# A change to a kernel

A Trainium2 kernel in raw Bass. Each change is traced through the code before it is run; then its result is given, and at the end why.

## The inputs

From the reference program:

~~~python
D_MODEL = 1024
BATCH = 1
SEQ = 512
DEPTH = 2
HEAD_DIM = 64
ROPE_THETA = 10000.0
Q_BLOCK = 128
A_HEADS = 8
A_KV_HEADS = 2
A_WINDOW = 128
B_HEADS = 4
IDX_HEADS = 4
IDX_DIM = 64
IDX_TOPK_MAX = 256
IDX_W_SCALE = (IDX_HEADS * IDX_DIM) ** -0.5
C_HEADS = 4
C_NOPE = 64
C_ROPE = 32
C_V = 64
C_Q_RANK = 256
C_KV_RANK = 128
A_Q = A_HEADS * HEAD_DIM
A_KV = A_KV_HEADS * HEAD_DIM
B_Q = B_HEADS * HEAD_DIM
B_KV = HEAD_DIM
IDX_Q = IDX_HEADS * IDX_DIM
IN_SPLITS = (A_Q, A_KV, A_KV, B_Q, B_KV, B_KV, IDX_Q, IDX_DIM, IDX_HEADS, C_Q_RANK, C_KV_RANK, C_ROPE)
IN_COLS = A_Q + 2 * A_KV + B_Q + 2 * B_KV + IDX_Q + IDX_DIM + IDX_HEADS + C_Q_RANK + C_KV_RANK + C_ROPE
MIX_WIDTH = A_HEADS * HEAD_DIM + B_HEADS * HEAD_DIM + C_HEADS * C_V
N_EXPERTS = 16
N_GROUPS = 4
EXPERTS_PER_GROUP = N_EXPERTS // N_GROUPS
TOP_K = 2
D_EXPERT = 256
DEEPNORM_ALPHA = (2 * DEPTH) ** 0.25
DEEPNORM_BETA = (8 * DEPTH) ** -0.25
LN_EPS = 1e-5
RMS_EPS = 1e-6
N_A_LAYERS = DEPTH // 2
def setup_inputs(seed=0):
    out = dict(first_inputs(seed))
    for name, value in second_inputs(seed + 1).items():
        if name != "x":
            out[name + "_2"] = value
    return out
def setup_inputs(seed=0):
    import zlib
    import numpy as np
    out = dict(_drawn_inputs(seed))
    spreads = {}
    factors = {'attn_sinks': 6.903, 'c_q_norm_g': 8.0, 'c_kv_norm_g': 8.0}
    for name, (base, spread) in spreads.items():
        noise = np.random.default_rng([zlib.crc32(name.encode()), seed]).standard_normal(out[name].shape)
        drawn = base * np.exp(spread * noise) if base else spread * noise
        out[name] = __import__('jax').numpy.asarray(drawn.astype(out[name].dtype))
    for name, factor in factors.items():
        out[name] = (out[name] * factor).astype(out[name].dtype)
    return out
~~~

## The kernel

This version passes the check below. Parts that the changes do not touch are left out, as marked.

~~~python
from contextlib import ExitStack
import numpy as np
import concourse.bass as bass
from concourse import mybir
F32, F32R, I32 = mybir.dt.float32, mybir.dt.float32r, mybir.dt.int32
ALU = mybir.AluOpType
ACT = mybir.ActivationFunctionType
AX = mybir.AxisListType
P, T, D, L = 128, 512, 1024, 2
KD = D // P
NT = T // P
HD = 64
# ... lines 13 to 16 left out
RING = 2
SLOT = 12 * P + 32
# ... lines 19 to 33 left out
W_FULL, W_KR, W_VA, W_VB, W_UP, W_DOWN = KD * P, KD * 64, KD * P, KD * 68, 12 * P, GK * P
FIRST = [("head", 8), ("head", 9), ("head", 10), ("vb", 0), ("c", 0), ("c", 1), ("c", 2), ("kr", 0), ("va", 0), ("head", 4),
# ... lines 36 to 41 left out
def build_program(nc, a, out):
    keys_dram = [nc.dram_tensor(f"keys_scratch_{n}", (P, KD * T), F32R, kind="Internal").ap() for n in ("hi", "lo")]
    with ExitStack() as ctx:
# ... lines 45 to 57 left out
        xs_hi = sb("xs_hi", [P, KD, T], F32R)
        at_xs_lo = cursor[0]
        xs_lo = sb("xs_lo", [P, KD, T], F32R)
# ... lines 61 to 63 left out
        w_hi = sb("w_hi", [P, RING, SLOT], F32R)
        at_w_lo = cursor[0]
        w_lo = sb("w_lo", [P, RING, SLOT], F32R)
# ... lines 67 to 77 left out
        ngain = sb("ngain", [P, 13, KD])
# ... lines 79 to 160 left out
        yd = sb("y_dilated", [P, KD, T])
# ... lines 162 to 165 left out
        FOUR_HI = [w2_hi[:, 0, :], w2_hi[:, 1, :], w_hi[:, 0, 0:W_FULL], w_hi[:, 1, 0:W_FULL]]
        FOUR_LO = [w2_lo[:, 0, :], w2_lo[:, 1, :], w_lo[:, 0, 0:W_FULL], w_lo[:, 1, 0:W_FULL]]
        FOUR_BANKS = (0, 1, 5, 6, 7, 4)
        AHEAD = [[F_SIZE[FIRST[q][0]] for q in range(4)], [W_FULL] * 4]
        ps = ctx.enter_context(nc.psum_tensor("ps", [P, 8, T], F32))
        STAT, RB, MB, CENTRE = 2, 3, 4, 0
        sem = lambda name: ctx.enter_context(nc.semaphore(name))
# ... lines 173 to 180 left out
        tile_ready, xs_hi_done, xs_ready = sem("tile_ready"), sem("xs_hi_done"), sem("xs_ready")
# ... lines 182 to 228 left out
        NORM = {n: 6 + i for i, n in enumerate(
            ["ffn0", "ffn0_out", "pool", "pool_out", "ffn1", "ffn1_out", "ffn2", "ffn2_out",
             "dilated", "dilated_out", "ffn3", "ffn3_out"])}
        SQ = {n: 8 * (i - 6) + 32 for n, i in NORM.items()}
        PAIRED = {"pool": (5, 6), "dilated": (4, 5)}
        X_NEW = {"pool": 0, "ffn1": 8, "ffn2": 16, "dilated": 24, "ffn3": 32}
        GAIN = {"ffn0": 0, "ffn0_out": 1, "pool": 2, "pool_out": 3, "ffn1": 4, "ffn1_out": 5, "ffn2": 6,
# ... lines 236 to 295 left out
        def _(sp):
# ... lines 297 to 299 left out
            for s in range(2):
                half = slice(s * KD // 2, (s + 1) * KD // 2)
                sp.dma_start(x[:, half, :].rearrange("p k t -> p (k t)"),
                             a["xT"][:, half.start * T:half.stop * T]).then_inc(x_landed[s], 16)
# ... lines 304 to 309 left out
            for l in range(L):
                j = l * JL
                def first_weights(i):
                    kind, n = FIRST[i]
# ... lines 314 to 406 left out
        def _(pool):
# ... lines 408 to 412 left out
            def add_up(n0, values=None):
                for m in range(1, KD - 2 if values is None else KD - 1):
                    hold(pool, sq_ready, n0 + m + 1)
# ... lines 416 to 421 left out
            for l in range(L):
                ahead = 4 if l > 0 else 2
                pool.wait_ge(w_split, RING + 2 * l * JL + ahead)
                for i in range(ahead, 18):
                    jp, s_, n = l * JL + i // 2, i % 2, F_SIZE[FIRST[i][0]]
                    pool.wait_ge(w_hi_done, 2 * jp + s_ + 1)
                    nc.gpsimd.tensor_tensor(w_lo[:, s_, 0:n], stage[:, s_, 0:n], w_hi[:, s_, 0:n].bitcast(F32), ALU.subtract)\
# ... lines 429 to 447 left out
            add_up(SQ["ffn0"])
            hold(pool, place_free, L + 1)
            pool.dma_start(dcol[:, :], a["dcol"]).then_inc(pos_landed, 16)
            pool.dma_start(sum1[:, :].bitcast(I32).rearrange("p (a t) -> p a t", a=1), a["pos"].partition_broadcast(P)).then_inc(pos_landed, 16)
            for name in ("ffn0_out", "pool", "pool_out", "ffn1", "ffn1_out", "ffn2"):
                add_up(SQ[name])
            for i, ms in enumerate(KEY_TILES):
                hold(pool, hk_split, ms[-1] + 1)
                for half, ahead, d in ((hs_hi, w2_hi, keys_dram[0]), (hs_lo, w2_lo, keys_dram[1])):
                    src = flat(ahead)[:, 0:3 * T] if i == 0 else flat(half)[:, (GK - KD + ms[0]) * T:(GK - KD + ms[-1] + 1) * T]
# ... lines 458 to 460 left out
            add_up(SQ["ffn2_out"])
# ... lines 462 to 464 left out
            add_up(SQ["dilated"])
            hold(pool, place_free, L + 3)
            pool.dma_start(flat(mask_d), a["mask_d"]).then_inc(mask_landed, 16)
            for name in ("dilated_out", "ffn3", "ffn3_out"):
                add_up(SQ[name])
        @block.tensor
        def _(pe):
            def three(o, lh, ll, rh, rl_, start, stop):
                pe.matmul(o, lh, rh, start=start, stop=False)
                pe.matmul(o, lh, rl_, start=False, stop=False)
                return pe.matmul(o, ll, rh, start=False, stop=stop)
# ... lines 476 to 487 stand in the diff
                                     xs_hi[:, k, :], xs_lo[:, k, :], k == 0, k == KD - 1)
                        if k == KD - 1:
                            last.then_inc(acc_full, 1)
            def first_four(jp, ap, fill, M3=P, meanwhile=None):
                pe.wait_ge(w_split, 2 * (jp + 1) + 2 + RING)
                for b in range(2):
                    pe.wait_ge(acc_free[b], ap + 1)
# ... lines 495 to 500 stand in the diff
                        last = three(ps[0:M, FOUR_BANKS[q], :], FOUR_HI[q][:, at], FOUR_LO[q][:, at],
                                     xs_hi[:, k, :], xs_lo[:, k, :], k == 0, k == KD - 1)
                        if k == KD - 1:
                            last.then_inc(acc_full, 1)
            def job(jp, s, ap, b, hi, lo, K=KD, M=P, waits=None, before=None, order=None, bank=None):
                begin(jp, s, ap, b)
                b = b if bank is None else bank
                for i, k in enumerate(order or range(K)):
# ... lines 509 to 512 left out
                    last = three(ps[0:M, b, :], w_hi[:, s, k * M:k * M + M], w_lo[:, s, k * M:k * M + M],
                                 hi[:, k, :], lo[:, k, :], i == 0, i == K - 1)
# ... lines 515 to 520 left out
            def stats(n, tables):
                pe.wait_ge(stat_in, n + 1)
                for i, t in enumerate(tables):
# ... lines 524 to 527 left out
            def layer_sums(n, n0):
                at = [slice(q * P, q * P + P) for q in range(NT)]
                pe.wait_ge(sq_used, n0 + KD + 1)
# ... lines 531 to 536 left out
                pe.wait_ge(sq_ready, n0 + KD)
# ... lines 538 to 552 left out
            def norm_sums(n0):
                for m in (None, KD - 2, KD - 1):
                    if m is None:
                        pe.wait_ge(sq_used, n0 + KD)
                    else:
                        pe.wait_ge(sq_ready, n0 + m + 1)
# ... lines 559 to 565 left out
            def keep_clock(n, b=7, w=NT):
                for _ in range(n):
                    pe.matmul(ps[:, b, 0:w * P], ident[:, :], ident[:, :].unsqueeze(1).to_broadcast([P, w, P]), start=True, stop=True)
            def with_stats(n0, tile_job, n=None):
                for m in range(KD):
                    tile_job(m)
                if n is None:
                    norm_sums(n0)
                else:
                    layer_sums(n, n0)
# ... lines 576 to 581 left out
            def spread(n, banks):
                pe.wait_ge(rstd_ready, n + 1)
                for i, b in enumerate(banks):
# ... lines 585 to 678 left out
            def moe(l, c):
# ... lines 680 to 694 left out
                for k in range(KD):
# ... lines 696 to 701 left out
                    for i, t in [(i, t) for t in range(NT) for i in range(4)] if k == 0 else [(i, t) for i in range(4) for t in range(NT)]:
                        if k == 0 and i == 0:
                            pe.wait_ge(sel_ready, l * NT + t + 1)
                        s0, n, half = parts_x[i]
# ... lines 706 to 786 left out
            for l in range(L):
# ... lines 788 to 800 left out
                if l == 0:
                    for s in range(2):
                        job(j, s, c, s, xs_hi, xs_lo, waits=(xs_ready, 0))
                else:
                    first_four(j, c, 2 * l, M3=68)
                for i in range(2 if l == 0 else 4, 17):
                    late = {2: 2, 3: 2}.get(i // 2, 0) if l > 0 else 0
                    job(j + i // 2, i % 2, c + i // 2 - late, i % 2, xs_hi, xs_lo, M={"kr": 64, "vb": 68}.get(FIRST[i][0], P),
                        bank=FOUR_BANKS[i] if l > 0 and i < 6 else None)
# ... lines 810 to 822 left out
                for i in range(4):
                    pe.wait_ge(acc_free[(i + 1) % 2], c + 8 + (i + 1) // 2 + 1)
                    for k in range(2):
# ... lines 826 to 828 left out
                        last = three(ps[:, (i + 1) % 2, :], w_hi[:, 1, m:m + P], w_lo[:, 1, m:m + P],
# ... lines 830 to 832 left out
                for i in range(2):
                    pe.wait_ge(acc_free[(i + 1) % 2], c + 10 + (i + 1) // 2 + 1)
                    m = 8 * P + i * P
                    three(ps[:, (i + 1) % 2, :], w_hi[:, 1, m:m + P], w_lo[:, 1, m:m + P],
                          cs_hi[:, 2, :], cs_lo[:, 2, :], True, True).then_inc(acc_full, 1)
                for i in range(2):
                    pe.wait_ge(acc_free[(i + 1) % 2], c + 11 + (i + 1) // 2 + 1)
                    for t in (2 * i, 2 * i + 1):
                        last = three(ps[:, (i + 1) % 2, 256 * (t % 2):256 * (t % 2) + 256],
                                     cs_hi[:, 2, t * P:t * P + P], cs_lo[:, 2, t * P:t * P + P],
                                     w_hi[:, 1, 10 * P:12 * P], w_lo[:, 1, 10 * P:12 * P], True, True)
# ... lines 844 to 855 left out
                with_stats(l * 16, lambda m: job(j + 9 + m // 2, m % 2, c + 12 + (m + 1) // 2, 1 - m % 2, xs_hi, xs_lo,
                                                 before=mixed if m == 0 else None,
                                                 order=(0, 1, 2, 3, 6, 7, 4, 5) if m == 0 else None), 2 * l)
                keep_clock(1)
# ... lines 860 to 871 left out
                for k in range(KD):
# ... lines 873 to 875 left out
                    pe.wait_ge(xs_ready, l * 16 + 8 + k + 1)
                    last = three(ps[0:E, 1, :], wr_hi[:, k * E:k * E + E], wr_lo[:, k * E:k * E + E],
                                 xs_hi[:, k, :], xs_lo[:, k, :], k == 0, k == KD - 1)
# ... lines 879 to 888 left out
                for t in range(NT):
                    last = pe.transpose(ps[:, STAT, t * E:t * E + E], gates_t[:, t * P:t * P + P], ident[0:E, 0:E])
                last.then_inc(logits_full, 1)
                moe(l, c)
# ... lines 893 to 899 stand in the diff
                    spread(NORM[name], [RB])
                    for s in range(2):
                        job(j + 1, s, c, s, hi, lo)
                    return
                first_four(j, c, FILL[name], meanwhile=lambda: norm_sums(SQ[name]))
                spread(NORM[name], [RB])
                for s in range(2):
                    job(j + 2, s, c, s, hi, lo, bank=FOUR_BANKS[4 + s])
                for s in range(2):
                    job(j + 3, s, c + 1, s, hi, lo)
            def dense(name):
                j, c, n = JS[name], AS[name], int(name[3])
                first_jobs(name, j, c)
                for g in range(2):
                    with pe.Fori(4 - 4 * g, GK) as i:
                        for s in range(2):
                            job(j + 15 * g + i, s, c + 15 * g + i, s, xs_hi, xs_lo)
                    h_tiles = (h_ready, n * 22 + g * GK)
                    if g == 0:
                        with pe.Fori(0, 4) as i:
                            for s in range(2):
                                job(j + 11 + i, s, c + 11 + i, s, hs_hi, hs_lo, K=GK, waits=h_tiles if s == 0 else None)
# ... lines 922 to 930 stand in the diff
                with pe.Fori(2, 4) as i:
                    for s in range(2):
                        job(j + i, s, c + i, s, xs_hi, xs_lo)
                for g in range(4):
                    pe.wait_ge(k_ready, 2 * g + 2)
                    for s in range(2):
# ... lines 937 to 945 stand in the diff
                    n_rope, n_unit, n_v = L * N_ROPE + p2 * 12, L * UNITS + p2 * 16, p2 * 6
                    for e in range(2):
                        jp, cp = j + p2 * 9 + 6 * e, c + p2 * 9 + 6 * e
                        if p2 + e > 0:
                            pe.wait_ge(o_split, p2 * 8 + 4 * e)
                        for i in range(6):
                            hi, lo = (xs_hi, xs_lo) if i < 3 else (ks_hi, ks_lo)
# ... lines 953 to 955 left out
                            if p2 + e + i == 0:
                                first_pair(j, c, FILL["dilated"], PAIRED["dilated"], lambda: norm_sums(SQ["dilated"]))
                                spread(NORM["dilated"], [RB])
                            elif p2 + e > 0 or i > 1:
                                job(jp + i // 2, i % 2, cp + i // 2 - late, i % 2, hi, lo)
# ... lines 961 to 967 left out
                        if e == 1:
                            keep_clock(5, 6)
                        pe.wait_ge(heads_ready, n_rope + 6 * e + 6)
                        pe.wait_ge(act_copied, L * COPIES + n_v + 6)
                        attend_wide(UD[e], n_unit + 8 * e)
                for p2 in range(2):
                    two_pairs(p2)
# ... lines 975 to 983 stand in the diff
            dense("ffn2")
            dilated()
            dense("ffn3")
        @block.scalar
        def _(act):
            copy = lambda o, i: nc.scalar.activation(o, i, ACT.Copy)
            def split(jp, s, n, free_at=None):
# ... lines 991 to 993 left out
                copy(w_hi[:, s, 0:n], stage[:, s, 0:n]).then_inc(w_hi_done, 1)
            def split_first(jp, q, n=W_FULL, free_at=None):
# ... lines 996 to 998 left out
                copy(FOUR_HI[q][:, 0:n], stage[:, q % 2, 0:n]).then_inc(w_hi_done, 1)
# ... lines 1000 to 1002 left out
            def take_x(name):
                for m in range(KD):
                    act.wait_ge(x_new, X_NEW[name] + m + 1)
                    t, hi = x[:, m, :], xs_hi[:, m, :]
                    if name == "dilated":
                        t, hi = by_class(t), by_class(hi, True)
                    nc.scalar.activation(hi, t, ACT.Identity, scale=ngain[:, GAIN[name], m:m + 1]).then_inc(xs_hi_done, 1)
                    if name == "ffn3" and m == 0:
                        split_first(JS[name], 3, W_FULL, 2 * AS[name])
                    square(SQ[name] + m, m % 2, x[:, m:m + 1, :])
            def layer_norm(f, g):
                for m in range(KD):
                    act.wait_ge(tile_ready, 8 * f + m + 1)
                    for o in (x[:, m, :], xs_hi[:, m, :]):
                        last = nc.scalar.activation(o, norm_tile(m), ACT.Identity, bias=lng[:, g + 1, m:m + 1],
                                                    scale=lng[:, g, m:m + 1])
                    last.then_inc(xs_hi_done, 1)
            def last_layer_norm():
                f = 2 * L
                for m in range(KD):
                    act.wait_ge(tile_ready, 8 * f + m + 1)
                    nc.scalar.activation(x[:, m, :], norm_tile(m), ACT.Identity, bias=lng[:, 3, m:m + 1], scale=lng[:, 2, m:m + 1])
                    nc.scalar.activation(xs_hi[:, m, :], norm_tile(m), ACT.Identity, bias=lng_f[:, 1, m:m + 1],
                                         scale=lng_f[:, 0, m:m + 1]).then_inc(xs_hi_done, 1)
                    act.drain()
                    square(SQ["ffn0"] + m, m % 2, x[:, m:m + 1, :])
# ... lines 1029 to 1033 left out
            def attend(l):
# ... lines 1035 to 1049 left out
                for n in range(N + 6):
# ... lines 1051 to 1058 left out
                    if n - 5 in LAST:
# ... lines 1060 to 1063 left out
                        copy(xs_hi[:, ba["tiles"], ba["at"]:ba["at"] + P],
# ... lines 1065 to 1131 left out
            def rows_high(l, half):
                act.wait_ge(xt_full, 2 * l + half + 1)
                for t in range(NT):
                    if half == 0 and t in (0, 3):
                        act.wait_ge(routed, l * (KD - 1) + (1 if t == 0 else KD - 1))
                    copy(xt_hi[:, t, half * T:half * T + T], ps[:, 4 + t, :]).then_inc(xt_hi_done, 1)
            def moe(l):
                gu0, st0 = l * 4 * STEPS, l * STEPS
                def hi(st, u):
# ... lines 1141 to 1191 left out
            for m in range(KD):
                if m % 4 == 0:
                    act.wait_ge(x_landed[m // 4], 16)
                copy(xs_hi[:, m, :], x[:, m, :]).then_inc(xs_hi_done, 1)
# ... lines 1196 to 1199 left out
            for l in range(L):
# ... lines 1201 to 1209 left out
                for i in range(17):
                    kind, n = FIRST[i]
# ... lines 1212 to 1281 left out
            def dense(name, after):
# ... lines 1283 to 1314 left out
                down_squares(SQ[name + "_out"], j + 27, c + 26, W_DOWN, after)
# ... lines 1316 to 1326 left out
            for m in range(8):
# ... lines 1328 to 1330 left out
                nc.scalar.activation(xs_hi[:, m, :], ps[:, m % 2, :], ACT.Identity, scale=pgain[:, m:m + 1]).then_inc(xs_hi_done, 1)
            down_squares(SQ["pool_out"], j + 9, c + 8, W_FULL, "ffn1")
            dense("ffn1", "ffn2")
# ... lines 1334 to 1361 left out
            down_squares(SQ["dilated_out"], j + 19, c + 18, 4 * P, "ffn3", yd)
            dense("ffn3", None)
        @block.vector
        def _(v):
            V = nc.vector
            tt, ts, stt = V.tensor_tensor, V.tensor_scalar, V.scalar_tensor_tensor
            def split(jp, s, n):
                v.wait_ge(w_hi_done, 2 * jp + s + 1)
                tt(w_lo[:, s, 0:n], stage[:, s, 0:n], w_hi[:, s, 0:n].bitcast(F32), ALU.subtract).then_inc(w_split, 1)
# ... lines 1371 to 1377 stand in the diff
                    v.wait_ge(sq_used, n0 + KD + 2)
                r, mean, var, t = small[:, 0:8], small[:, 8:12], small[:, 16:24], small[:, 24:32]
                w = 8 if kind == "c" else 4
                if kind == "ln":
                    ts(mean, ps[:, STAT, 4:8], -1.0 / D, None, ALU.mult)
                    v.drain().then_inc(mean_ready, 1)
                    tt(t[:, 0:4], mean, mean, ALU.mult)
                    v.drain()
                    stt(var[:, 0:4], ps[:, STAT, 0:4], 1.0 / D, t[:, 0:4], ALU.mult, ALU.subtract)
                    v.drain()
                    ts(var[:, 0:4], var[:, 0:4], LN_EPS, None, ALU.add)
                elif kind == "rms":
                    ts(var[:, 0:4], ps[:, STAT, 0:4], 1.0 / D, RMS_EPS, ALU.mult, ALU.add)
                else:
                    ts(var[:, 0:4], ps[:, STAT, 0:4], 1.0 / 256, RMS_EPS, ALU.mult, ALU.add)
# ... lines 1393 to 1414 stand in the diff
            def low_part(name, m):
                v.wait_ge(xs_hi_done, 8 * FILL[name] + m + 1)
                t, hi, lo = x[:, m, :], xs_hi[:, m, :].bitcast(F32), xs_lo[:, m, :]
                if name == "dilated":
                    t, hi, lo = by_class(t), by_class(hi, True), by_class(lo, True)
                stt(lo, t, ngain[:, GAIN[name], m:m + 1], hi, ALU.mult, ALU.subtract).then_inc(xs_ready, 1)
            def attention_norm(n, f, n0):
# ... lines 1422 to 1427 left out
                norm(n, "ln", n0, meanwhile=centre)
                V.tensor_copy(rstd[:, :], ps[:, RB, :])
                v.drain()
                for i in range(KD + 3):
# ... lines 1432 to 1436 left out
                    if i >= 3:
                        v.wait_ge(xs_hi_done, 8 * f + i - 2)
                        tt(xs_lo[:, i - 3, :], x[:, i - 3, :], xs_hi[:, i - 3, :].bitcast(F32), ALU.subtract).then_inc(xs_ready, 1)
            def layer_norm(n, f, src, n0, last=False):
# ... lines 1441 to 1445 left out
                norm(n, "ln", n0, meanwhile=centre)
                lag = 2
                for i in range(KD + lag):
# ... lines 1449 to 1452 left out
                    if i >= lag:
# ... lines 1454 to 1456 left out
                        else:
                            v.wait_ge(xs_hi_done, 8 * f + m + 1)
                            tt(xs_lo[:, m, :], x[:, m, :], xs_hi[:, m, :].bitcast(F32), ALU.subtract).then_inc(xs_ready, 1)
# ... lines 1460 to 1468 left out
            def top_round(work):
                v.drain()
                V.max(max8[:, :], work)
                v.drain()
                V.match_replace(work, max8[:, :], work, TAKEN)
            def attend(l, rounds):
                c0, N = l * UNITS, len(UN)
                ROUND_UNITS = ([n for n in range(32) if n % 4 < 3] + list(range(32, 48, 2)))[:len(rounds)]
                def mask_scores(n):
# ... lines 1478 to 1483 left out
                    V.tensor_tensor_reduce(prob[:, b, 0:W], ps[:, S_BANKS[n % 3], 0:W], un["mask"], -un["scale"], init, ALU.add, ALU.min,
# ... lines 1485 to 1489 left out
                def normalise(B):
# ... lines 1491 to 1498 left out
                    V.reciprocal(rinv[:, s_, 0:nh], total)
# ... lines 1500 to 1511 left out
                def low(B):
# ... lines 1513 to 1516 left out
                    tt(xs_lo[:, at[0], at[1]], ps[:, 0, 0:nt * P].rearrange("p (a n) -> p a n", n=P),
                       xs_hi[:, at[0], at[1]].bitcast(F32), ALU.subtract).then_inc(ot_split, 1)
# ... lines 1519 to 1535 left out
            def attend_wide(U, c0, hi_of, lo_of):
# ... lines 1537 to 1544 left out
                def normalise(n):
# ... lines 1546 to 1549 left out
                    ts(dprob[b], dprob[b], col[:, b, 3:4], None, ALU.mult).then_inc(p_norm, 1)
# ... lines 1551 to 1565 left out
            def out_tile(ap, s, m, Y, add):
# ... lines 1567 to 1570 left out
                else:
                    ts(ym, ps[:, s:s + 1, :], 1.0, None, ALU.mult).then_inc(acc_free[s], 1)
# ... lines 1573 to 1589 left out
            def rest_of_first(after):
                if after in PAIRED:
                    split(JS[after], 1, W_FULL)
                else:
                    for q in ((1, 2) if after == "ffn3" else (3,)):
                        split_first(JS[after], q)
# ... lines 1596 to 1645 left out
            def row_low(l, half, t):
                at = slice(half * T, half * T + T)
                v.wait_ge(xt_hi_done, (2 * l + half) * NT + t + 1)
                tt(xt_lo[:, t, at], ps[:, 4 + t, :], xt_hi[:, t, at].bitcast(F32), ALU.subtract).then_inc(xt_split, 1)
            def slots_of(l, gh):
# ... lines 1651 to 1680 left out
                ts(gid[:, 0:3], tile_g, 3.0, None, ALU.min).then_inc(gid_ready, 1)
# ... lines 1682 to 1686 left out
                for t in range(NT):
                    ts(sel[:, t, :], const(C_IOTA, SLOTS), slot[:, t:t + 1], None, ALU.is_equal).then_inc(sel_ready, 1)
            def experts(l):
                gu0, st0 = l * 4 * STEPS, l * STEPS
                gate = rt[:, 4, 0:4 * NTILES]
                def lo(st, u):
# ... lines 1693 to 1698 left out
                def hidden_slot(st):
                    v.wait_ge(silu_done, st0 + st + 1)
                    by_f = lambda t: t[:, st % 2, :].rearrange("p (f n) -> p f n", f=2)
                    stt(by_f(h_slot), by_f(sg_slot), gate[:, st:st + 1], gate_or_up(st, 1), ALU.mult, ALU.mult).then_inc(h_done, 1)
                v.wait_ge(g_hi_done, l + 1)
                tt(g_lo[:, :], rt[:, 0, :], g_hi[:, :].bitcast(F32), ALU.subtract).then_inc(g_split, 1)
                for u in range(3):
                    lo(0, u)
                by_tile = lambda ap: ap.rearrange("p (a n) -> p a n", n=P)
                for k in range(KD):
                    b, at = 4 * (k % 2), slice(k * P, k * P + P)
                    v.wait_ge(xg_full, 4 * (l * KD + k) + 2)
                    ts(xg_lo[:, 0:NT, at], by_tile(ps[:, b + 1, :]), 1.0, None, ALU.mult).then_inc(xg_by_dve, 1)
                    v.wait_ge(xg_full, 4 * (l * KD + k) + 3)
                    ts(xg_hi[:, NT:NTILES, at], by_tile(ps[:, b + 2, 0:SLOTS - T]), 1.0, None, ALU.mult).then_inc(xg_by_dve, 1)
                lo(0, 3)
                v.wait_ge(gs_full, l + 1)
                V.tensor_reduce(gate.rearrange("p (a j) -> p a j", j=4),
                                ps[:, 2, 0:NTILES * E].rearrange("p (a g j) -> p a j g", g=4, j=4), AX.X, ALU.add)
                v.drain()
                lo(0, 4)
                for u in range(4):
                    lo(1, u)
                hidden_slot(0)
                for st in range(STEPS):
# ... lines 1724 to 1726 left out
                    if st + 2 < STEPS:
                        lo(st + 2, 0)
                        lo(st + 2, 1)
                    if st + 2 < STEPS:
                        lo(st + 2, 2)
                        lo(st + 2, 3)
                    if st + 1 < STEPS:
                        hidden_slot(st + 1)
                        lo(st + 1, 4)
                    if 1 <= st <= NTILES:
                        if st == 1:
                            v.wait_ge(row_copied, l + 1)
                        ts(selt[:, st - 1, :], slot_row[:, :], dc[:, C_COL + st - 1:C_COL + st], None, ALU.is_equal).then_inc(selt_ready, 1)
# ... lines 1740 to 1749 left out
            def hidden(ap, n, k, bank=1):
# ... lines 1751 to 1758 left out
                ts(hs_hi[:, bass.ds(k, 1), :], h3, 1.0, None, ALU.mult)
# ... lines 1760 to 1767 left out
            for m in range(KD):
                v.wait_ge(xs_hi_done, m + 1)
                tt(xs_lo[:, m, :], x[:, m, :], xs_hi[:, m, :].bitcast(F32), ALU.subtract).then_inc(xs_ready, 1)
                if m % 4 == 3:
                    split(0, m // 4, W_FULL)
# ... lines 1773 to 1778 stand in the diff
                ts(nsink[:, :], nsink[:, :], -1.0, None, ALU.mult)
                if l == L - 1:
                    for i in range(2):
                        tt(lng_f[:, i, :], lng[:, 2 + i, :], ngain[:, GAIN["ffn0"], :], ALU.mult)
                cos, sin = tabs[:, 0:1, :], tabs[:, 1:2, :]
                def index_sum(n):
                    qt, h = IX[n]
                    work, src, wcol = maskb[:, qt, 0:(qt + 1) * P], rl[:, n % 2, 0:(qt + 1) * P], vb[:, qt, 64 + h:65 + h]
                    if n == 0:
                        v.wait_ge(act_copied, l * COPIES + 1)
                        V.tensor_copy(maskb[:, 0, 0:P], mask_c[:, 3 * P:T])
                    v.drain()
                    v.wait_ge(ix_relu, l * len(IX) + n + 1)
                    if h == 0:
                        ts(work, src, wcol, None, ALU.mult).then_inc(ix_used, 1)
                    else:
                        stt(work, src, wcol, work, ALU.mult, ALU.add).then_inc(ix_used, 1)
                    if h == 3:
                        v.drain()
                        stt(work, mask_c[:, (3 - qt) * P:T], CAUSAL / MASKED, work, ALU.mult, ALU.add)
                rounds = [maskb[:, qt, 0:(qt + 1) * P] for qt in range(1, NT) for i in range(TOPK // 8)]
                early, n_rope = 0, 0
                for i in range(17):
                    kind, n = FIRST[i]
# ... lines 1803 to 1805 left out
                    if i == 11:
                        norm_columns(3 * l, "c", l)
                    if kind == "head":
                        rope(2 * c + i, l * N_ROPE + n_rope, i % 2, heads[:, n:n + 1, :], cos, sin,
                             FOUR_BANKS[i] if l > 0 and i < 6 else None)
                        n_rope += 1
                    elif kind == "c":
# ... lines 1813 to 1819 left out
                    elif kind == "kr":
# ... lines 1821 to 1828 left out
                    if i == 13:
                        v.wait_ge(rb_full, 3 * l + 1)
                        for n in range(3):
                            stt(cfeat[:, n, :], cfeat[:, n, :], cg[:, n:n + 1], ps[:, (RB, RB, MB)[n], :], ALU.mult, ALU.mult)\
# ... lines 1833 to 1837 left out
                    for _ in range(ROUNDS_EARLY.get(i, 0)):
# ... lines 1839 to 1850 left out
                for m in range(KD):
# ... lines 1852 to 1855 left out
                    stt(x[:, m, :], x[:, m, :], ALPHA, ps[:, b, :], ALU.mult, ALU.add).then_inc(acc_free[b], 1)
                attention_norm(3 * l + 1, 2 * l + 1, l * 16)
                v.wait_ge(dc_made, l + 1)
                ts(dc[:, C_UPPER:C_UPPER + P], mask_a[:, 0:P], 0.0, None, ALU.is_equal)
# ... lines 1860 to 1862 left out
                for m in range(KD):
# ... lines 1864 to 1866 left out
                    stt(x[:, m, :], x[:, m, :], ALPHA, ps[:, m % 2, :], ALU.mult, ALU.add).then_inc(acc_free[m % 2], 1)
                layer_norm(3 * l + 2, 2 * l + 2, x, l * 16 + 8, l == L - 1)
                v.drain().then_inc(place_free, 1)
            def statistics(name):
                def second_weights():
                    for s in range(2):
                        split(JS[name] + (1 if name in PAIRED else 2), s, W_FULL)
# ... lines 1874 to 1881 stand in the diff
                    tt(x[:, m, :], x[:, m, :], tmp[:, m % 2, :], ALU.add).then_inc(x_new if after else y_final, 1)
                if after is None or after in PAIRED:
                    for m in range(KD + (3 if after else 1)):
                        if m < KD:
                            scaled(m)
                        if 1 <= m <= KD:
                            added(m - 1)
                        if after and m >= 3:
                            low_part(after, m - 3)
                        v.drain()
                else:
                    scaled(0)
                    v.drain()
                    added(0)
                    for m in range(KD):
                        if m < KD - 1:
                            scaled(m + 1)
                        if m == 0 and after == "ffn3":
                            split_first(JS[after], 3)
                        v.drain()
                        low_part(after, m)
                        if m < KD - 1:
                            added(m + 1)
                    v.drain()
                if after:
                    statistics(after)
            def dense(name, after):
                j, c, n = JS[name], AS[name], int(name[3])
                for i in range(2):
                    scale_gate(c + i, FOUR_BANKS[2 * i])
                    hidden(c + i, 22 * n + i, i, FOUR_BANKS[2 * i + 1])
                for g in range(2):
                    jg, c_g = j + 15 * g, c + 15 * g
                    n_g = 22 * n + GK * g
                    def hidden_tile(i, banks=(0, 1)):
                        split(jg + 1 + i, 0, W_FULL)
                        scale_gate(c_g + i, banks[0])
                        split(jg + 1 + i, 1, W_FULL)
                        hidden(c_g + i, n_g + i, i, banks[1])
# ... lines 1921 to 1923 left out
                    if g == 0:
                        hidden_tile(2, FOUR_BANKS[4:6])
# ... lines 1926 to 1946 left out
                    if name == "ffn0" and g == 1:
                        v.wait_ge(tab_done, 2)
                        ts(dtab[:, 1, :], dtab[:, 1, :], dcol[:, 1:2], None, ALU.mult)
                    out_tiles(jg + 12, c_g + GK, W_DOWN, after if g == 1 else "same", y, g == 1)
                    if g == 0:
                        split(jg + 15, 1, W_FULL)
                        if name == "ffn0":
# ... lines 1954 to 1960 stand in the diff
                V.tensor_copy(turns, sum1[:, :].bitcast(I32))
                v.drain()
                ts(ang, turns, dcol[:, 0:1], None, ALU.mult)
                v.drain()
            def reduce_angles(i):
                shift, ang, turns = (0.25, 0.0)[i], sum2[:, :], sq[:, 0, :]
                ts(turns, ang, 1.0 / (2 * np.pi), shift, ALU.mult, ALU.add)
                v.drain()
                ts(turns, turns, 12582912.0, None, ALU.add)
                v.drain()
                ts(turns, turns, 12582912.0, None, ALU.subtract)
                v.drain()
                o = dtab[:, i, :]
                for part in TWO_PI:
                    stt(o, turns, -part, ang if part == TWO_PI[0] else o, ALU.mult, ALU.add)
                    v.drain()
                if i == 0:
                    ts(o, o, float(np.pi / 2), None, ALU.add)
                    v.drain()
                ts(o, o, PI_BELOW, -PI_BELOW, ALU.min, ALU.max).then_inc(tab_in, 1)
                v.drain()
            def keys_input(ms):
                for m in ms:
                    stt(y[:, m, :], x[:, m, :], ngain[:, GAIN["keys"], m:m + 1], rstd[:, :], ALU.mult, ALU.mult).then_inc(hk_ready, 1)
                for m in ms:
                    v.wait_ge(hk_hi_done, m + 1)
                    hi, lo = key_place(m)
                    tt(by_class(lo, True), by_class(y[:, m, :]), by_class(hi, True).bitcast(F32), ALU.subtract).then_inc(hk_split, 1)
# ... lines 1989 to 1991 left out
            V.memset(u0[:, 0:16], 0.0)
            V.memset(uw[:, 0, 0:16], 0.0)
            V.memset(uw[:, 1, 0:16], 0.0)
# ... lines 1995 to 1998 left out
            for m in range(KD):
# ... lines 2000 to 2015 left out
                stt(t, src[:, 16:16 + T], 1.0 / (2 << g), u0[:, 16:16 + T], ALU.mult, ALU.subtract)
# ... lines 2017 to 2021 left out
            for m in range(KD):
                split(j + 5 + m // 2, m % 2, 2 * P if m < 6 else W_FULL)
                v.wait_ge(xs_hi_done, 8 * FILL["pool_out"] + m + 1)
                stt(xs_lo[:, m, :], ps[:, m % 2, :], pgain[:, m:m + 1], xs_hi[:, m, :].bitcast(F32), ALU.mult, ALU.subtract)\
# ... lines 2026 to 2032 stand in the diff
            v.drain().then_inc(place_free, 1)
            cos, sin = dtab[:, 0:1, :], dtab[:, 1:2, :]
            q_tab = [t[:, :].rearrange("p (a t) -> p a t", a=1) for t in (sum1, sum2)]
            for i in range(2):
# ... lines 2037 to 2050 left out
                    attend_wide(UD[e], L * UNITS + p2 * 16 + 8 * e,
                                lambda un: dm_hi[:, 2 * p2 + e, un["at"]:un["at"] + P],
                                lambda un: dm_lo[:, 2 * p2 + e, un["at"]:un["at"] + P])
            def back_in_order(ap, s, m, Y, add):
                v.wait_ge(acc_full, 2 * ap + s + 1)
# ... lines 2056 to 2062 stand in the diff
    return w.reshape(k, P, -1).transpose(1, 0, 2).reshape(P, -1)
def columns(w):
    return np.stack([tiles(w[:, i:i + P]) for i in range(0, w.shape[1], P)])
def rope_rows(rows, dim, positions):
# ... lines 2067 to 2099 left out
def lay_out(i):
# ... lines 2101 to 2133 left out
    out["ngain"] = cat([cols(g) for g in i["norm_gain_2"].reshape(12, D)] + [cols(i["kv_norm_gain_2"])], axis=1)
# ... lines 2135 to 2162 left out
~~~

## The check

Each version is built for the chip and then run in the instruction-level simulator with its race detector on. The run must end, and the outputs must be finite and agree with the reference within bounds. A version can fail by a data race, a semaphore race, a deadlock, NaN or inf, wrong values, a read of memory that it has not written, or a refusal by the build. The simulator fills memory that was never written with NaN and refuses most reads of bytes that still belong to an earlier tile. The race detector takes semaphore waits and drains, with what follows from them, as order. Queue order serves between TensorE's matmuls and transposes, except in the row-tile case below; on another engine it does not order a compute instruction's write after an earlier compute instruction's read, whatever the distance. It also counts as data races, when nothing orders them, two engines on one PSUM bank and 32-partition quadrant, reads included; two matmuls from different row tiles of one tiling mode into one bank and quadrant; and two Pool instructions in which different Q7 cores both read or both write the same 16 partitions, the cores being counted from each operand's start partition. A wait on an engine's compute instruction covers its earlier compute instructions. Most reads of SBUF or PSUM bytes last written under another tensor's name are refused, padding included.

## Change 1, to the kernel above

~~~diff
--- before.py
+++ after.py
@@ -476,12 +476,23 @@
             def begin(jp, s, ap, b):
                 pe.wait_ge(w_split, 2 * jp + s + 1 + RING)
                 pe.wait_ge(acc_free[b], ap + 1)
+            def first_tile(fill, outs):
+                pe.wait_ge(xs_hi_done, 8 * fill + 1)
+                for o, hi, lo in outs:
+                    pe.matmul(o, hi, xs_hi[:, 0, :], start=True, stop=False)
+                    pe.matmul(o, lo, xs_hi[:, 0, :], start=False, stop=False)
+                pe.wait_ge(xs_ready, 8 * fill + 1)
+                for o, hi, _ in outs:
+                    pe.matmul(o, hi, xs_lo[:, 0, :], start=False, stop=False)
             def first_pair(jp, ap, fill, banks, meanwhile=None):
                 for s in range(2):
                     begin(jp, s, ap, s)
                 for k in range(KD):
                     if k == KD - 1 and meanwhile is not None:
                         meanwhile()
+                    if k == 0:
+                        first_tile(fill, [(ps[:, banks[s], :], w_hi[:, s, 0:P], w_lo[:, s, 0:P]) for s in range(2)])
+                        continue
                     pe.wait_ge(xs_ready, 8 * fill + k + 1)
                     for s in range(2):
                         last = three(ps[:, banks[s], :], w_hi[:, s, k * P:k * P + P], w_lo[:, s, k * P:k * P + P],
@@ -495,6 +506,10 @@
                 for k in range(KD):
                     if k == KD - 1 and meanwhile is not None:
                         meanwhile()
+                    if k == 0:
+                        first_tile(fill, [(ps[0:M, FOUR_BANKS[q], :], FOUR_HI[q][:, 0:M], FOUR_LO[q][:, 0:M])
+                                          for q, M in enumerate((P, P, P, M3))])
+                        continue
                     pe.wait_ge(xs_ready, 8 * fill + k + 1)
                     for q, M in enumerate((P, P, P, M3)):
                         at = slice(k * M, k * M + M)
@@ -893,7 +908,7 @@
                 spread_mean(2 * l + 1, MB)
                 keep_clock(1)
                 spread(3 * l + 2, [RB])
-                keep_clock(5)
+                keep_clock(3)
             def first_jobs(name, j, c, hi=xs_hi, lo=xs_lo):
                 if name in PAIRED:
                     first_pair(j, c, FILL[name], PAIRED[name], lambda: norm_sums(SQ[name]))
@@ -922,9 +937,11 @@
                 with_stats(SQ[name + "_out"],
                            lambda m: job(j + 26 + m // 2, m % 2, c + 26 + m // 2, m % 2, hs_hi, hs_lo, K=GK,
                                          waits=h_tiles if m == 0 else None))
-                keep_clock(3)
+                keep_clock(1)
                 spread(NORM[name + "_out"], [RB])
-                keep_clock(5 if n < 3 else 0)
+                if n < 3:
+                    keep_clock(2)
+                    keep_clock(1, 7, 2)
             def pooling():
                 j, c = JS["pool"], AS["pool"]
                 first_jobs("pool", j, c)
@@ -937,9 +954,10 @@
                         job(j + 4 + g, s, c + 4 + g, s, po_hi[:, 2 * g:2 * g + 2, :], po_lo[:, 2 * g:2 * g + 2, :], K=2)
                 with_stats(SQ["pool_out"], lambda m: job(j + 8 + m // 2, m % 2, c + 8 + m // 2, m % 2, xs_hi, xs_lo,
                                                          waits=(xs_ready, FILL["pool_out"] * 8) if m == 0 else None))
-                keep_clock(3)
+                keep_clock(1)
                 spread(NORM["pool_out"], [RB])
-                keep_clock(5)
+                keep_clock(2)
+                keep_clock(1, 7, 2)
             def dilated():
                 j, c = JS["dilated"], AS["dilated"]
                 def two_pairs(p2):
@@ -975,9 +993,10 @@
                 pe.wait_ge(o_split, 16)
                 with_stats(SQ["dilated_out"],
                            lambda m: job(j + 18 + m // 2, m % 2, c + 18 + m // 2, m % 2, dm_hi, dm_lo, K=4))
-                keep_clock(3)
+                keep_clock(1)
                 spread(NORM["dilated_out"], [RB])
-                keep_clock(5)
+                keep_clock(2)
+                keep_clock(1, 7, 2)
             dense("ffn0")
             pooling()
             dense("ffn1")
@@ -1371,7 +1390,7 @@
             def split_first(jp, q, n=W_FULL):
                 v.wait_ge(w_hi_done, 2 * jp + q + 1)
                 tt(FOUR_LO[q][:, 0:n], stage[:, q % 2, 0:n], FOUR_HI[q][:, 0:n].bitcast(F32), ALU.subtract).then_inc(w_split, 1)
-            def norm_columns(n, kind, n0, half=False):
+            def norm_columns(n, kind, n0):
                 if kind == "c":
                     v.wait_ge(stat_full, n0 + 1)
                 else:
@@ -1393,22 +1412,16 @@
                     ts(var[:, 4:8], ps[:, STAT, 4:8], 1.0 / 128, RMS_EPS, ALU.mult, ALU.add)
                 v.drain()
                 r, var, t = r[:, 0:w], var[:, 0:w], t[:, 0:w]
-                ts(t.bitcast(I32), var.bitcast(I32), 1, None, ALU.logical_shift_right)
-                v.drain()
-                ts(r.bitcast(I32), t.bitcast(I32), -1.0, float(0x5F3759DF), ALU.mult, ALU.add)
-                v.drain()
-                for _ in range(3):
-                    stt(t, r, -0.5, r, ALU.mult, ALU.mult)
-                    v.drain()
-                    tt(t, t, var, ALU.mult)
-                    v.drain()
-                    stt(r, t, 1.5, r, ALU.add, ALU.mult)
-                    v.drain()
-                if half:
-                    ts(r, r, 0.5, None, ALU.mult)
+                V.tensor_scalar(r, var, 1.0, -0.5, ALU.mult, ALU.add)
+                v.drain()
+                stt(t, r, -0.5, r, ALU.mult, ALU.mult)
+                v.drain()
+                tt(t, t, var, ALU.mult)
+                v.drain()
+                stt(r, t, 1.5, r, ALU.add, ALU.mult)
                 v.drain().then_inc(rstd_ready, 1)
-            def norm(n, kind, n0, half=False, meanwhile=None):
-                norm_columns(n, kind, n0, half)
+            def norm(n, kind, n0, meanwhile=None):
+                norm_columns(n, kind, n0)
                 if meanwhile is not None:
                     meanwhile()
                 hold(v, rb_full, n + 1)
@@ -1773,6 +1786,8 @@
             v.wait_ge(const_landed, 144)
             v.wait_ge(wr_hi_done, 1)
             tt(wr_lo[:, :], wr[:, :], wr_hi[:, :].bitcast(F32), ALU.subtract).then_inc(wr_ready, 1)
+            for name in ("ffn0_out", "ffn1_out", "ffn2_out", "ffn3_out"):
+                ts(ngain[:, GAIN[name], :], ngain[:, GAIN[name], :], 0.5, None, ALU.mult)
             for l in range(L):
                 j, c = l * JL, l * AL
                 v.wait_ge(layer_landed, l * 48 + 48)
@@ -1874,8 +1889,8 @@
                 norm(NORM[name], "rms", SQ[name], meanwhile=second_weights)
                 V.tensor_copy(rstd[:, :], ps[:, RB, :])
                 v.drain()
-            def residual(name, t, half, after):
-                norm(NORM[name], "rms", SQ[name], half, (lambda: rest_of_first(after)) if after else None)
+            def residual(name, t, after):
+                norm(NORM[name], "rms", SQ[name], (lambda: rest_of_first(after)) if after else None)
                 def scaled(m):
                     stt(tmp[:, m % 2, :], t[:, m, :], ngain[:, GAIN[name], m:m + 1], ps[:, RB, :], ALU.mult, ALU.mult)
                 def added(m):
@@ -1954,7 +1969,7 @@
                             reduce_angles(1)
                 if name == "ffn0":
                     v.drain().then_inc(place_free, 1)
-                residual(name + "_out", y, True, after)
+                residual(name + "_out", y, after)
             def angles():
                 v.wait_ge(pos_landed, 32)
                 ang, turns = sum2[:, :], sq[:, 0, :]
@@ -2026,7 +2041,7 @@
                     .then_inc(xs_ready, 1)
                 v.drain().then_inc(acc_free[m % 2], 1)
             out_tiles(j + 9, c + 8, W_FULL, "ffn1", y, False)
-            residual("pool_out", y, False, "ffn1")
+            residual("pool_out", y, "ffn1")
             dense("ffn1", "ffn2")
             j, c = JS["dilated"], AS["dilated"]
             dense("ffn2", "dilated")
@@ -2056,7 +2071,7 @@
                 ts(Y[:, bass.ds(m, 1), :].rearrange("p a (i c) -> p a c i", c=4),
                    ps[:, s:s + 1, :].rearrange("p a (c i) -> p a c i", c=4), 1.0, None, ALU.mult).then_inc(acc_free[s], 1)
             out_tiles(j + 19, c + 18, 4 * P, "ffn3", yd, False, back_in_order)
-            residual("dilated_out", yd, False, "ffn3")
+            residual("dilated_out", yd, "ffn3")
             dense("ffn3", None)
 def tiles(w):
     k = w.shape[0] // P
~~~

### Trace

1. The hunks in order.
- `begin` area: new `first_tile(fill, outs)` on PE. It reads `xs_hi`, `xs_lo` tile 0 and the weights, writes the banks in `outs`, and waits on `xs_hi_done` and `xs_ready`.
- `first_pair`, `first_four`: trip k = 0 goes through `first_tile`, then `continue`.
- After the layer norm: `keep_clock(5)` becomes `keep_clock(3)`, bank 7.
- `dense`, `pooling`, `dilated`: fewer `keep_clock` matmuls, one with w=2, bank 7.
- `norm_columns`: `half` is dropped. The shift-and-subtract seed and three Newton rounds become one `V.tensor_scalar` and one round, in `small`.
- `norm`: signature and call lose `half`.
- After `wr_ready`: four in-place halvings of `ngain` rows.
- `residual` and its four calls lose `half`.

2. `first_tile` arithmetic. The old k = 0 trip gave hi·xh with start, hi·xl, lo·xh. The new one gives hi·xh with start=True, lo·xh, then hi·xl with start=False. The three products are the same. In `first_four` the slices are `0:M`, equal to `k * M:k * M + M` at k = 0, and M is 128, 128, 128, M3. In `first_pair` the slice is `0:P`. Is a stop or an increment lost? `acc_full` is raised only at k = KD - 1, which still goes through `three`, so none is lost. `meanwhile` fires at k = 7 only.

3. Does a start clear another open group? In `first_four` the banks are 0, 1, 5, 6. In `first_pair` they are (5, 6) or (4, 5). Each group has its own bank, so `first_mm`, which by the Trainium skill's PSUM page clears bits over the whole bank, touches no other group. Closed by `FOUR_BANKS = (0, 1, 5, 6, 7, 4)`.

4. The wait `xs_hi_done >= 8 * fill + 1`. `low_part` waits for `8 * FILL[name] + m + 1` on the same semaphore, so m = 0 gives the same number. For layer 1 the fill is 2*l = 2, and `layer_norm` on DVE waits `8 * f + m + 1` with f = 2l + 2 called at l = 0, which is f = 2. The counts agree. `xs_lo` tile 0 is still read only after `xs_ready >= 8 * fill + 1`.

5. Are the target banks free earlier than before? PE now writes after ACT's tile 0 and no longer after DVE's low part. In the second half's `take_x` ACT's tile follows `act.wait_ge(x_new, X_NEW[name] + m + 1)`, an increment by DVE after its earlier reads of the banks. PE also waits `acc_free` for banks 0 and 1. In `layer_norm` the ACT tile follows `tile_ready`, from DVE. ACT reads `norm_tile(m)`, whose definition is left out, so whether it touches bank 0, 1, 5 or 6 cannot be settled here. No printed line shows a conflict.

6. The `keep_clock` changes. Bank 7 is written by PE alone in these places, each matmul with start=True, stop=True, and no semaphore is raised. `keep_clock(1, 7, 2)` writes columns 0:256 from a broadcast of shape [P, 2, P]. It fits the bank. Fewer of them removes no wait.

7. Halved gains. Old code halved r when `half` was True, which was only for `residual(name + "_out", y, True, after)` in `dense`, so for ffn0 to ffn3. The new loop halves exactly `ffn0_out` to `ffn3_out`. `scaled` multiplies by `ngain[:, GAIN[name], m]` once, so the factor 0.5 is kept. The `lng_f` product uses `GAIN["ffn0"]`, row 0, which stays whole. The halving sits outside `for l in range(L)`, so it runs once, after `const_landed, 144`, while the load of `ngain` itself is in omitted lines. Many drains stand before the first `scaled`. This place closes.

8. The new root. `var` holds mean square plus epsilon, or for the layer norms variance plus epsilon, and r must become var^-0.5. The new seed line is `V.tensor_scalar(r, var, 1.0, -0.5, ALU.mult, ALU.add)`, with the same argument order as `ts(var[:, 0:4], ps[:, STAT, 0:4], 1.0 / D, RMS_EPS, ALU.mult, ALU.add)`. It gives r0 = var·1.0 − 0.5. No power is taken. Is that a usable seed for one Newton round r = r0·(1.5 − 0.5·var·r0²)?
- var = 1: r0 = 0.5, r = 0.5·1.375 = 0.6875, where 1 is right.
- var = 0.01: r0 = −0.49, r ≈ −0.73, where 10 is right.
- var = 2: r0 = 1.5, r = 1.5·(1.5 − 2.25) = −1.125, where 0.707 is right.
- var = 36: r0 = 35.5, r ≈ −8.0e5, where 0.167 is right.
The result has the wrong size and often the wrong sign. Newton's method does not repair this in one round; for large var the error grows as −0.5·var⁴.

9. Is the result overwritten or unused? `.then_inc(rstd_ready, 1)` follows directly, `spread` broadcasts it through RB, `attention_norm`, `layer_norm` and `residual` multiply by it, and `statistics` copies it into `rstd`. No later line restores it, so every output depends on it. Finite wrong values are the least outcome.

10. Does it stay finite? Follow the layer norms, where `stt(x[:, m, :], x[:, m, :], ALPHA, ps..., ALU.mult, ALU.add)` precedes each norm. DEEPNORM_ALPHA is 4^0.25 = 1.414. Assume x of unit variance (its draw is left out).
- Norm 1 at l = 0: var ≈ 2 plus the attention part. At var = 2, |r| = 1.125 and the spread is 1.6. At 2.2, r ≈ −2.85 and the spread is 4.2.
- Norm 2: from 1.6, var ≈ 5.1, r0 = 4.6, r ≈ −235, spread ≈ 530. From 4.2, var ≈ 36, spread ≈ 4.8e6.
- Norm 1 at l = 1: from 530, var ≈ 5.6e5, r ≈ −5e22, spread about 4e25. From 4.8e6, var ≈ 4.6e13, r0² ≈ 2e27, and `tt(t, t, var, ALU.mult)` reaches about −5e40, past the fp32 limit of 3.4e38, so −inf.
- From 4e25 the next sum of squares overflows, as 1.6e51 exceeds the limit, and var is inf.
An infinite r times a centred value gives inf, and the split `x - xs_hi` turns inf − inf into NaN. In the softmaxes and matmuls it spreads.

11. Could it stay finite? Only if x is drawn small, with var well below 1 everywhere. Then r ≈ −0.75 and values stay bounded but wrong. The c-norm gains are multiplied by 8, which pushes towards growth.

12. Weighing. Scheduling changes show no fault in the printed lines. The seed is wrong on every schedule. Growth of order var⁴ over four layer norms makes inf and then NaN the expected first symptom; finite wrong values remain possible if the unseen draw is small. The forecast is NaN or inf.

Verdict before the run: it produces NaN or inf (chance of passing: 2 in 100).

### Result

The version produced NaN or inf.

~~~text
NonfiniteError: small_64 has 3456 nonfinite elements, 21.09375%
~~~

## Trying a fix

Step 8 found this fault, and step 10 its growth. `small_64` is likely the tensor `small`, which holds `r`, `var` and `t`; its 3456 nonfinite elements are 27 for each of 128 partitions. The seed line must raise `var` to -0.5, not add -0.5.

~~~diff
--- before.py
+++ after.py
@@ -1413,5 +1413,5 @@
                 v.drain()
                 r, var, t = r[:, 0:w], var[:, 0:w], t[:, 0:w]
-                V.tensor_scalar(r, var, 1.0, -0.5, ALU.mult, ALU.add)
+                V.tensor_scalar(r, var, 1.0, -0.5, ALU.mult, ALU.pow)
                 v.drain()
                 stt(t, r, -0.5, r, ALU.mult, ALU.mult)
~~~

With the power as second operation the seed is already `var` to the -0.5, and the one Newton round then keeps and refines it; `var` is positive by `RMS_EPS` or `LN_EPS`. Operands, drains and the increment of `rstd_ready` stay. The new risk is that no printed line uses this operation, so the build may refuse it, and that steps 4 and 5 rest on left-out lines, where a race hidden so far could show. Both seem unlikely. Chance of passing: 88 in 100.

The patched version was refused by the build.

~~~text
DOES NOT COMPILE: (TensorScalarPtr: I-19056)Source Kernel "kernel:"File "kernel.py",line 1415 [INTERNAL_ERROR] [NCC_IXCG864] ISA check failed
 6# 0x000055E617BD459B in bin/walrus_driver
[cut]
~~~

### A second try, on top of the first

The first try's arithmetic was not disproved, but its patch fell short: the build refused it, so nothing ran. The message names a `TensorScalarPtr` at line 1415 of `kernel.py` and `ISA check failed`; counted from the hunk headers, that is the patched seed line, whose second operation is the power. The rest of the stack names only the code generator and is cut. The seed still has to be near `var` to the -0.5, from operations the build accepts on this engine. The version before the change has such a seed: it shifts the bits of `var` right by one and subtracts them from 0x5F3759DF. That seed is only good to a few percent, and one round leaves an error near 2e-3, so the three rounds belong to it and return with it.

~~~diff
--- before.py
+++ after.py
@@ -1413,11 +1413,15 @@
                 v.drain()
                 r, var, t = r[:, 0:w], var[:, 0:w], t[:, 0:w]
-                V.tensor_scalar(r, var, 1.0, -0.5, ALU.mult, ALU.pow)
-                v.drain()
-                stt(t, r, -0.5, r, ALU.mult, ALU.mult)
-                v.drain()
-                tt(t, t, var, ALU.mult)
-                v.drain()
-                stt(r, t, 1.5, r, ALU.add, ALU.mult)
+                ts(t.bitcast(I32), var.bitcast(I32), 1, None, ALU.logical_shift_right)
+                v.drain()
+                ts(r.bitcast(I32), t.bitcast(I32), -1.0, float(0x5F3759DF), ALU.mult, ALU.add)
+                v.drain()
+                for _ in range(3):
+                    stt(t, r, -0.5, r, ALU.mult, ALU.mult)
+                    v.drain()
+                    tt(t, t, var, ALU.mult)
+                    v.drain()
+                    stt(r, t, 1.5, r, ALU.add, ALU.mult)
+                    v.drain()
                 v.drain().then_inc(rstd_ready, 1)
             def norm(n, kind, n0, meanwhile=None):
~~~

Every restored instruction stood in the version that passed, on the same `small` slices, so build and accuracy should hold. `half` stays dropped and its 0.5 stays in the gains; `first_tile` and the shorter `keep_clock` runs stay too. What remains is a fault that the bad seed hid: a race of `first_tile` with reads in left-out lines, or `ngain` halved before its load is covered. Steps 5 and 7 found no printed sign of either, so both weigh little. Chance of passing: 93 in 100.

The patched version passed the check.

The pass confirms the restored seed with three rounds; not run on a chip. The patch cures the fault and gives up the change's shorter root. Needing three rounds is unproven. "27 for each of 128 partitions" is an average, not a shown layout. "names only the code generator" is false: the stack also names `BackendPass` and `run_backend_driver`. The other hunks passed only together.

## Why change 1 failed

The deciding rule is arithmetic in the code: a single Newton round can be relied on to give the inverse root only from a seed already near it. Before the change the bit-pattern seed and its three rounds ensured that. A second rule came from the build: it refuses this Vector instruction with `ALU.pow` as second operation. The message does not name the operation, but it is all that differs from the seed line of change 1, which was built. A chip would be harmed by the seed too (not run): the Trainium skill's VectorE page gives fp32 compute, so the same wrong root arises.

The trace in hindsight. The forecast was right. Step 8 decided it, and step 10 carried it to overflow; their values recompute.

Step 11 is false in "Only if x is drawn small, with var well below 1 everywhere": at var = 1 the factor is 0.6875. With no added branch the next var is about 0.95 and the factor about 0.63, so values stay bounded there too. Step 1 is false in "its four calls": the diff changes the definition of `residual` and three calls.

The result settles step 11's doubt about a finite outcome. Step 10 assumed a unit-variance x and ignored most branch terms, and which norm overflows first stays unknown. Step 5 rested on the left-out `norm_tile`; the patched version keeps `first_tile`, the shorter `keep_clock` runs and the halved gains, and passes.

To carry over. When a change replaces the seed or cuts the rounds of a Newton inverse root, evaluate the new lines at a few values of the variance, large ones included, and follow the result through the residual chain to see whether it stays finite. Before mending it with an operation that no line of the kernel uses, allow for a refusal by the build.
